# A change to a kernel

A Trainium2 kernel in Tile. Each change is traced through the code before it is run; then its result is given, and at the end why.

## The inputs

From the reference program:

~~~python
D_MODEL = 2048
BATCH = 1
SEQ = 512
DEPTH = 1
BRANCH_W = D_MODEL // 2
HEAD_DIM = 128
N_HEADS_A = BRANCH_W // HEAD_DIM
DH_A = HEAD_DIM // 2
DV_A = HEAD_DIM
N_HEADS_B = BRANCH_W // HEAD_DIM
N_KV_B = N_HEADS_B // 4
GROUP_B = N_HEADS_B // N_KV_B
DH_B = HEAD_DIM
ROPE_THETA = 10000.0
GRID_W = 64
Q_BLOCK = 128
EPS = 1e-6
COL_SIZES = (
    N_HEADS_A * 2 * DH_A,
    N_HEADS_A * 2 * DH_A,
    N_HEADS_A * DV_A,
    BRANCH_W,
    N_HEADS_B * DH_B,
    N_KV_B * DH_B,
    N_KV_B * DH_B,
    BRANCH_W,
    D_MODEL,
    D_MODEL,
)
COL_TOTAL = int(sum(COL_SIZES))
SPLIT_POINTS = tuple(int(c) for c in np.cumsum(COL_SIZES)[:-1])
kernel_name = "hybrid_gated_diffattn_axialgqa_block"
_drawn_inputs = setup_inputs
def setup_inputs(seed: int = 0) -> dict:
    key = jax.random.key(seed)
    ks = jax.random.split(key, 16)
    f32 = jnp.float32
    x = jax.random.normal(ks[0], (BATCH, SEQ, D_MODEL), f32)
    norm_g = 1.0 + 0.01 * jax.random.normal(ks[1], (DEPTH, D_MODEL), f32)
    w_in = jax.random.normal(ks[2], (DEPTH, D_MODEL, COL_TOTAL), f32) * D_MODEL ** -0.5
    lambda_q1 = 0.1 * jax.random.normal(ks[3], (DEPTH, DH_A), f32)
    lambda_k1 = 0.1 * jax.random.normal(ks[4], (DEPTH, DH_A), f32)
    lambda_q2 = 0.1 * jax.random.normal(ks[5], (DEPTH, DH_A), f32)
    lambda_k2 = 0.1 * jax.random.normal(ks[6], (DEPTH, DH_A), f32)
    subln_g = 1.0 + 0.01 * jax.random.normal(ks[7], (DEPTH, DV_A), f32)
    q_norm_g = 1.0 + 0.01 * jax.random.normal(ks[8], (DEPTH, DH_B), f32)
    k_norm_g = 1.0 + 0.01 * jax.random.normal(ks[9], (DEPTH, DH_B), f32)
    w_out_a = jax.random.normal(ks[10], (DEPTH, BRANCH_W, D_MODEL), f32) * BRANCH_W ** -0.5
    w_out_b = jax.random.normal(ks[11], (DEPTH, BRANCH_W, D_MODEL), f32) * BRANCH_W ** -0.5
    w_o = jax.random.normal(ks[12], (DEPTH, D_MODEL, D_MODEL), f32) * D_MODEL ** -0.5
    final_g = 1.0 + 0.01 * jax.random.normal(ks[13], (D_MODEL,), f32)
    return {"x": x, "norm_g": norm_g, "w_in": w_in,
            "lambda_q1": lambda_q1, "lambda_k1": lambda_k1,
            "lambda_q2": lambda_q2, "lambda_k2": lambda_k2,
            "subln_g": subln_g, "q_norm_g": q_norm_g, "k_norm_g": k_norm_g,
            "w_out_a": w_out_a, "w_out_b": w_out_b, "w_o": w_o, "final_g": final_g}
def setup_inputs(seed=0):
    import zlib
    import numpy as np
    out = dict(_drawn_inputs(seed))
    spreads = {}
    factors = {'norm_g': 8.0,
     'lambda_q1': 8.0,
     'lambda_k1': 5.961,
     'lambda_q2': 8.0,
     'lambda_k2': 2.728,
     'subln_g': 8.0,
     'q_norm_g': 8.0,
     'k_norm_g': 8.0,
     'final_g': 5.551}
    for name, (base, spread) in spreads.items():
        noise = np.random.default_rng([zlib.crc32(name.encode()), seed]).standard_normal(out[name].shape)
        drawn = base * np.exp(spread * noise) if base else spread * noise
        out[name] = __import__('jax').numpy.asarray(drawn.astype(out[name].dtype))
    for name, factor in factors.items():
        out[name] = (out[name] * factor).astype(out[name].dtype)
    return out
~~~

## The kernel

This version passes the check below. Parts that the changes do not touch are left out, as marked.

~~~python
import math
from contextlib import ExitStack
import numpy as np
import concourse.bass as bass
import concourse.tile as tile
from concourse import mybir
from concourse._compat import with_exitstack
from concourse.masks import make_identity
F32 = mybir.dt.float32
F32R = mybir.dt.float32r
AF = mybir.ActivationFunctionType
ALU = mybir.AluOpType
AX = mybir.AxisListType
P = 128
D = 2048
S = 512
NT = S // P
NK = D // P
BW = 1024
EPS = 1e-6
LAM_INIT = 0.2
GRID_W = 64
O_QA, O_KA, O_VA, O_ZA, O_QB, O_KB, O_VB, O_ZB, O_GA, O_GB = (
    0, 1024, 2048, 3072, 4096, 5120, 5376, 5632, 6656, 8704,
)
COLS = 10752
B_KA, B_QA, B_VA, B_KB, B_VB, B_QB, V_ALL = 0, 8, 16, 24, 26, 28, 36
COLUMN = {
    first + i: c0 + i * P
    for first, n, c0 in ((B_KA, 8, O_KA), (B_QA, 8, O_QA), (B_VA, 8, O_VA), (B_KB, 2, O_KB), (B_VB, 2, O_VB), (B_QB, 8, O_QB))
    for i in range(n)
}
STRASSEN_BLOCKS = [(16, 17, 18, 19), (20, 21, 22, 23), (24, 25, 26, 27), (28, 29, 30, 31)]
FILL_BLOCKS = [(32, 33), (2, 10), (3, 11), (34, 35), (4, 12), (5, 13), (6, 14), (7, 15)]
HEADS = "B0 B1 A0 B2 B3 B4 B5 A1 A2 B6 B7 A3 A4 A5 A6 A7".split()
WIDE = "0125"
FILL_FIRST = 6
FILLS = "141 141 131 131 030 021 032 142 121 350 121 131 332 331 222 232".split()
@with_exitstack
def hybrid_block_kernel(
    ctx: ExitStack,
    tc: tile.TileContext,
    x, norm_g, w_in, lq1, lk1, lq2, lk2, subln_g, q_norm_g, k_norm_g,
    w_out_a, w_out_b, w_o, final_g, cos_a, sin_a, cos_b, sin_b, out,
):
    nc = tc.nc
    const = ctx.enter_context(tc.tile_pool(name="const", bufs=1))
    dram = ctx.enter_context(tc.tile_pool(name="dram", bufs=1, space=bass.MemoryType.DRAM))
    ps_pool = ctx.enter_context(tc.tile_pool(name="ps", bufs=1, space=bass.MemoryType.PSUM))
    banks = {}
    def share_banks(**kw):
        banks.update(kw)
    def bank(kind, shape):
        ring = banks[kind]
        ring.append(ring.pop(0))
        return ps_pool.tile([P, *shape], F32, name=kind, tag=f"bank{ring[-1]}")
    def acc_tile(*shape):
        return bank("acc", shape)
    def aux(*shape):
        return bank("aux", shape or (S,))
    wraw = ctx.enter_context(tc.tile_pool(name="wraw", bufs=1))
    wp = ctx.enter_context(tc.tile_pool(name="wp", bufs=3))
    ident = const.tile([P, P], F32, name="ident")
    make_identity(nc, ident)
    neg_half = const.tile([P, 4], F32, name="neg_half")
    nc.vector.memset(neg_half, -0.5)
    eps_t = const.tile([P, 1], F32, name="eps_t")
    nc.vector.memset(eps_t, EPS)
    sub_g, nlam = (const.tile([P, 1], F32, name=n) for n in ("sub_g", "nlam"))
    lsum = const.tile([P, 2], F32, name="lsum")
    ones = const.tile([P, P], F32R, name="ones")
    ones_f = const.tile([P, P], F32, name="ones_f")
    nc.vector.memset(ones_f, 1.0 / P)
    nc.vector.tensor_copy(out=ones, in_=ones_f)
    def rsqrt_pool(dst, ss, mul, add, n):
        nc.gpsimd.tensor_scalar(out=dst, in0=ss, scalar1=mul, scalar2=add, op0=ALU.mult, op1=ALU.add)
        nc.gpsimd.tensor_tensor(out=dst, in0=dst, in1=neg_half[:, :n], op=ALU.pow)
    def hi_lo(hi, lo, src):
        nc.scalar.copy(out=hi, in_=src)
        nc.vector.tensor_tensor(out=lo, in0=src, in1=hi.bitcast(F32), op=ALU.subtract)
    slots = [f"w_raw{i}" for i in range(8)]
    turn = [0]
    def raw_tile(slot, shape, dtype=F32):
        return wraw.tile([P, *shape], dtype, name="w_raw", tag=slots[slot])
    def split_w(raw, free=None):
        shape = list(raw.shape)
        if free is None:
            hi = wp.tile(shape, F32R, name="w_hi", tag="w_hi")
            lo = wp.tile(shape, F32R, name="w_lo", tag="w_lo")
        else:
            hi, lo = (raw_tile(free + i, shape[1:], F32R) for i in range(2))
        hi_lo(hi, lo, raw)
        return hi, lo
    def load_w(w, pieces, kc, step):
        raw = raw_tile(turn[0] % 8, (step, sum(n for _, n in pieces)))
        turn[0] += 1
        at = 0
        for c0, n in pieces:
            nc.sync.dma_start(
                out=raw[:, :, at:at + n],
                in_=w[kc * P:(kc + step) * P, c0:c0 + n].rearrange("(k p) n -> p k n", p=P),
            )
            at += n
        return raw
    def stream_steps(w, pieces, nk, natural, act, done, order=None, early=None, halves=False):
        width = sum(n for _, n in pieces)
        step = 1024 // width
        order = order or list(range(0, nk, step))
        cols = width // P
        if natural:
            per = S // width
            units = [(t // per, slice(t % per * width, t % per * width + width), slice(None), (t,),
                      t % per == 0, t % per == per - 1) for t in range(NT)]
        elif halves:
            per = 1
            units = [(c, slice(h * 256, h * 256 + 256), slice(c * P, c * P + P), (h,), h == 0, h == 1)
                     for h in range(2) for c in range(cols)]
        else:
            per = 1
            units = [(c, slice(None), slice(c * P, c * P + P), (), True, True) for c in range(cols)]
        acc = [acc_tile(S) for _ in range(units[-1][0] + 1)]
        group = 2 if halves else 1
        for at in range(0, nk // step, group):
            kcs = order[at:at + group]
            ws = [split_w((early or {}).get(kc) or load_w(w, pieces, kc, step)) for kc in kcs]
            for u in range(2):
                part = units[u * len(units) // 2:(u + 1) * len(units) // 2]
                for kc, (hi, lo) in zip(kcs, ws):
                    for b, place, sl, what, first, last in part:
                        for k in range(step):
                            ah, al = act(kc + k, *what)
                            wh, wl = hi[:, k, sl], lo[:, k, sl]
                            ops = ((ah, wh), (ah, wl), (al, wh)) if natural else ((wh, ah), (wl, ah), (wh, al))
                            for i, (l, r) in enumerate(ops):
                                nc.tensor.matmul(out=acc[b][:, place], lhsT=l, rhs=r,
                                                 start=first and kc == order[0] and k == 0 and i == 0,
                                                 stop=last and kc == order[-1] and k == step - 1 and i == 2)
                        if kc == order[-1] and last:
                            done(b * per, acc[b])
                    yield
    def stream(*args, **kw):
        for _ in stream_steps(*args, **kw):
            pass
    def strassen(w, c_left, c_right, act, natural, tmp, done, tail=None, before={}):
        H = NK // 2
        def load(slot, half, c0):
            tiles = []
            for p in range(2):
                r = raw_tile(slot * 2 + p, (4, 256))
                row = (half * H + p * 4) * P
                nc.sync.dma_start(out=r, in_=w[row:row + 4 * P, c0:c0 + 256].rearrange("(k p) n -> p k n", p=P))
                tiles.append(r)
            return tiles
        def sub(dst, x0, x1):
            for d, u, v in zip(dst, x0, x1):
                nc.vector.tensor_tensor(out=d, in0=u, in1=v, op=ALU.subtract)
        def product(name, b, by_row=False, parts=None):
            if name in before:
                before[name]()
            ps = [acc_tile(256) for _ in range(2)] if by_row else acc_tile(2, 256)
            ah, al = act[name]
            parts = parts or {}
            steps = [(p, u) for p in range(2) for u in range(2)]
            if by_row:
                steps = [(p, u) for u in range(2) for p in range(2)]
            for n, (p, u) in enumerate(steps):
                if p not in parts:
                    parts[p] = split_w(b[p])
                hi, lo = parts[p]
                sl = slice(u * P, (u + 1) * P)
                for k in range(4):
                    kk = p * 4 + k
                    if natural:
                        ops = ((ah[:, kk, sl], hi[:, k, :]), (al[:, kk, sl], hi[:, k, :]),
                               (ah[:, kk, sl], lo[:, k, :]))
                    else:
                        ops = ((hi[:, k, sl], ah[:, kk, :]), (hi[:, k, sl], al[:, kk, :]),
                               (lo[:, k, sl], ah[:, kk, :]))
                    for i, (l, r) in enumerate(ops):
                        nc.tensor.matmul(out=ps[u] if by_row else ps[:, u, :], lhsT=l, rhs=r,
                                         start=n % (2 if by_row else 4) == 0 and k == 0 and i == 0,
                                         stop=n % 2 == 1 and (by_row or n == 3) and k == 3 and i == 2)
            return ps
        def plus(dst, ps, sb):
            nc.vector.tensor_tensor(out=dst, in0=ps, in1=sb, op=ALU.add)
            return dst
        b11 = load(0, 0, c_left)
        b21 = load(2, 1, c_left)
        b12 = load(1, 0, c_right)
        b22 = load(3, 1, c_right)
        p1 = product("a11", b11)
        u = tmp()
        nc.scalar.copy(out=u, in_=p1)
        p2 = product("a12", b21)
        sub(b11, b12, b11)
        p5 = product("s1", b11)
        done(0, 0, p2, u)
        sub(b11, b22, b11)
        p6 = product("s2", b11)
        plus(u, p6, u)
        t = plus(tmp(), p5, u)
        sub(b12, b22, b12)
        if tail:
            p4 = product("s4", b22)
            tail(u, p5, t)
            done(0, 1, p4, None)
        p3 = product("s3", b12)
        sub(b21, b21, b11)
        if tail:
            parts = {0: split_w(b21[0])}
            parts[1] = split_w(b21[1], 6)
            done(1, 1, p3, None)
            done(1, 0, product("a22", b21, True, parts), None)
        else:
            plus(u, p3, u)
            done(1, 1, p5, u)
            done(0, 1, product("s4", b22), t)
            done(1, 0, product("a22", b21), u)
        o = [slots[2 * i:2 * i + 2] for i in range(4)]
        slots[:] = o[1] + o[0] + o[3] + o[2]
    zg = dram.tile([2 * BW, S], F32, name="zg")
    gg = dram.tile([2 * D, S], F32, name="gg")
    og = dram.tile([2 * BW, S], F32, name="og")
    yg = dram.tile([D, S], F32, name="yg")
    pv = dram.tile([V_ALL, P, NT, P], F32, name="pv")
    def quarter(pool, name):
        return tuple(pool.tile([P, 8, 256], F32R, name=name + e, tag=name + e) for e in "hl")
    xa = ctx.enter_context(tc.tile_pool(name="xa", bufs=1))
    xw = [[xa.tile([P, 2, 8, 256], F32R, name=f"a{k + 1}{e}", tag=f"a{k + 1}{e}") for e in "hl"] for k in range(2)]
    xq = {f"a{t + 1}{k + 1}": tuple(v[:, t] for v in xw[k]) for t in range(2) for k in range(2)}
    def x_act(k, t):
        sl = slice(t % 2 * P, t % 2 * P + P)
        return tuple(v[:, k % 8, sl] for v in xq["a" + str(1 + t // 2) + str(1 + k // 8)])
    written = {}
    def keep_cols(blocks, t0, nt, v):
        for i, b in enumerate(blocks):
            written[b] = written.get(b, 0) + nt
            nc.sync.dma_start(out=pv[b, :, t0:t0 + nt, :], in_=v[:, :, i * P:(i + 1) * P])
    def column_pieces(blocks):
        pieces = []
        for b in blocks:
            if pieces and sum(pieces[-1]) == COLUMN[b]:
                pieces[-1] = (pieces[-1][0], pieces[-1][1] + P)
            else:
                pieces.append((COLUMN[b], P))
        return pieces
    def plain_cols(blocks, place, **kw):
        per = NT // len(blocks)
        def kept(t0, ps):
            o = place()
            nc.scalar.copy(out=o, in_=ps)
            keep_cols(blocks, t0, per, o.rearrange("p (t n) -> p t n", t=per))
        return stream_steps(w_in, column_pieces(blocks), NK, True, x_act, kept, **kw)
    def plain_rows(blocks, place, **kw):
        def kept(c, ps):
            o = place()
            nc.scalar.copy(out=o, in_=ps)
            written[blocks[c]] = NT
            nc.sync.dma_start(out=pv[blocks[c]].rearrange("p t n -> p (t n)"), in_=o)
        def act(k, half=None):
            return tuple(v[:, :, k % 8, :] if half is None else v[:, half, k % 8, :] for v in xw[k // 8])
        return stream_steps(w_in, column_pieces(blocks), NK, False, act, kept, **kw)
    share_banks(acc=[0, 1, 2, 3], aux=[4, 5, 6, 7])
    with tc.tile_pool(name="xs", bufs=1) as xs:
        for n in ("s1", "s2", "s3"):
            xq[n] = quarter(xs, n)
        sq = xs.tile([P, D], F32, name="sq", tag="s4h")
        with tc.tile_pool(name="xn", bufs=1) as xn:
            grow = xn.tile([NK, P], F32, name="grow")
            nc.sync.dma_start(out=grow, in_=norm_g.rearrange("o (c p) -> (o c) p", p=P))
            xt = xn.tile([P, NT, D], F32, name="xt")
            first = {}
            for t in range(NT):
                for i in range(2):
                    c = slice(i * (D // 2), (i + 1) * (D // 2))
                    nc.sync.dma_start(out=xt[:, t, c], in_=x[t * P:(t + 1) * P, c])
                if t == 1:
                    blocks = [B_KA, B_KA + 1, B_QA, B_QA + 1]
                    first = {kc: load_w(w_in, column_pieces(blocks), kc, 2) for kc in (0, 8)}
            gn = xn.tile([P, NK], F32, name="gn")
            ps = aux()
            nc.tensor.transpose(out=ps[:, :NK], in_=grow, identity=ident[:NK, :NK])
            nc.vector.tensor_copy(out=gn, in_=ps[:, :NK])
            for t in range(NT):
                ss = xn.tile([P, 2], F32, name="ss", tag="ss", bufs=4)
                for i in range(2):
                    c = slice(i * (D // 2), (i + 1) * (D // 2))
                    nc.scalar.activation(out=sq[:, c], in_=xt[:, t, c], func=AF.Square, accum_out=ss[:, i:i + 1])
                r = xn.tile([P, 1], F32, name="r", tag="r", bufs=4)
                nc.gpsimd.tensor_tensor(out=r, in0=ss[:, 0:1], in1=ss[:, 1:2], op=ALU.add)
                rsqrt_pool(r, r, 1.0 / D, EPS, 1)
                for c in (slice(0, 512), slice(512, 1024)):
                    v = xt[:, t].rearrange("p (k c) -> p k c", k=2)[:, :, c]
                    nc.vector.tensor_scalar(out=v, in0=v, scalar1=r, scalar2=None, op0=ALU.mult)
            xq["s4"] = quarter(xs, "s4")
            def turned_in(kp):
                v = xt.rearrange("p (t j) (k c) -> p t j k c", j=2, k=2)
                return v[:, :, :, :, kp * P:kp * P + 256]
            def x_quarters(kp):
                halves = [slice(0, 1), slice(1, 2)] if kp == 0 else [slice(0, 2)]
                tiles = [(kh, k) for kh in range(2) for k in range(kp, kp + 2)]
                ps = {i: aux(2, 256) for i in tiles}
                for th in halves:
                    for kh, k in tiles:
                        c = kh * 8 + k
                        for t in range(th.start * 2, th.stop * 2):
                            nc.tensor.transpose(out=ps[kh, k][:, t // 2, t % 2 * P:t % 2 * P + P],
                                                in_=xt[:, t, c * P:c * P + P], identity=ident)
                        hi, lo = (v[:, th, k, :] for v in xw[kh])
                        src, g = ps[kh, k][:, th, :], gn[:, c:c + 1]
                        nc.scalar.mul(out=hi, in_=src, mul=g)
                        nc.vector.scalar_tensor_tensor(out=lo, in0=src, scalar=g, in1=hi.bitcast(F32),
                                                       op0=ALU.mult, op1=ALU.subtract)
                for kh, k in tiles:
                    c = kh * 8 + k
                    nc.scalar.mul(out=turned_in(kp)[:, :, k - kp, kh, :], in_=ps[kh, k], mul=gn[:, c:c + 1])
            def x_sums(names):
                for kp in range(0, 8, 2):
                    a11, a12, a21, a22 = (turned_in(kp)[:, t, :, k, :] for t in range(2) for k in range(2))
                    for name in names:
                        dst, u, v, op = {"s1": (a22, a21, a22, ALU.add), "s2": (a22, a22, a11, ALU.subtract),
                                         "s4": (a12, a12, a22, ALU.subtract),
                                         "s3": (a21, a11, a21, ALU.subtract)}[name]
                        nc.vector.tensor_tensor(out=dst, in0=u, in1=v, op=op)
                        hi, lo = (q[:, kp:kp + 2, :] for q in xq[name])
                        hi_lo(hi, lo, dst)
                    yield
            def early():
                return xn.tile([P, 2, 256], F32, name="early", tag="early", bufs=2)
            start = plain_rows(blocks, lambda: early().rearrange("p a b -> p (a b)"), early=first, halves=True,
                               order=[k for kp in range(0, 8, 2) for k in (kp, 8 + kp)])
            sums = x_sums(("s1", "s2"))
            x_quarters(0)
            for kp in range(0, 8, 2):
                for n in range(3 if kp == 6 else 4):
                    next(start)
                    if n == 0 and kp < 6:
                        x_quarters(kp + 2)
                next(sums)
            for _ in start:
                pass
            def project(blocks, tmp, result, **kw):
                def kept(th, ch, ps, sb):
                    v = result(ps)
                    nc.vector.tensor_tensor(out=v, in0=ps, in1=sb, op=ALU.add)
                    if v is not ps:
                        keep_cols(blocks[ch * 2:ch * 2 + 2], th * 2, 2, v)
                strassen(w_in, COLUMN[blocks[0]], COLUMN[blocks[2]], xq, True, tmp, kept, **kw)
            results = []
            def in_xt(ps):
                results.append(ps)
                return ps if len(results) == 1 else xt[:, len(results) % 4, :S].rearrange("p (a b) -> p a b", a=2)
            def late_sums():
                for _ in x_sums(("s4", "s3")):
                    pass
                v = xt[:, 1, :S].rearrange("p (a b) -> p a b", a=2)
                nc.scalar.copy(out=v, in_=results[0])
                keep_cols(STRASSEN_BLOCKS[0][:2], 0, 2, v)
            project(STRASSEN_BLOCKS[0], early, in_xt, before={"s2": late_sums})
        with tc.tile_pool(name="sp", bufs=6) as sp:
            def tmp():
                return sp.tile([P, 2, 256], F32, name="kept", tag="kept")
            for blocks in STRASSEN_BLOCKS[1:]:
                project(blocks, tmp, lambda ps: tmp())
            nc.sync.dma_start(out=sub_g, in_=subln_g.rearrange("o p -> p o"))
            nc.vector.tensor_scalar(out=sub_g, in0=sub_g, scalar1=LAM_INIT - 1.0, scalar2=None, op0=ALU.mult)
            lam4, lprod = (sp.tile([P, n, 64], F32, name="lam", tag="kept") for n in (4, 2))
            for i, v in enumerate((lq1, lk1, lq2, lk2)):
                nc.sync.dma_start(out=lam4[:, i, :], in_=v.broadcast_to([P, 64]))
            for i in range(2):
                nc.vector.tensor_tensor(out=lprod[:, i, :], in0=lam4[:, 2 * i, :], in1=lam4[:, 2 * i + 1, :], op=ALU.mult)
            nc.vector.tensor_reduce(out=lsum, in_=lprod, axis=AX.X, op=ALU.add)
            nc.scalar.activation(out=lsum, in_=lsum, func=AF.Exp)
            nc.vector.tensor_tensor(out=nlam, in0=lsum[:, 1:2], in1=lsum[:, 0:1], op=ALU.subtract)
            nc.vector.tensor_scalar(out=nlam, in0=nlam, scalar1=-LAM_INIT, scalar2=None, op0=ALU.add)
            for c0, n, func, dst in ((O_ZA, BW, AF.Silu, zg[0:BW]), (O_ZB, BW, AF.Silu, zg[BW:]),
                                     (O_GA, D, AF.Sigmoid, gg[0:D]), (O_GB, D, AF.Sigmoid, gg[D:])):
                for g in range(0, n, S):
                    def gate(th, ch, ps, sb, g=g, func=func, dst=dst):
                        v = tmp()
                        nc.vector.tensor_tensor(out=v, in0=ps, in1=sb, op=ALU.add)
                        nc.scalar.activation(out=v, in_=v, func=func)
                        row = g + ch * 256
                        nc.sync.dma_start(
                            out=dst[row:row + 256, th * 256:th * 256 + 256].rearrange("(c p) t -> p c t", p=P),
                            in_=v)
                    strassen(w_in, c0 + g, c0 + g + 256, xq, False, tmp, gate)
    share_banks(acc=[4, 5], aux=[6, 7, 0, 1, 2, 3])
    ap = ctx.enter_context(ExitStack())
    at = ap.enter_context(tc.tile_pool(name="at", bufs=2))
    atc = ap.enter_context(tc.tile_pool(name="atc", bufs=1))
    tc.keep_in_program_order(nc.scalar.preload_act_table_set("natural_log_exp_and_others"))
    ca, sa = (atc.tile([P, S], F32, name=n) for n in ("ca", "sa"))
    for tl, src in ((ca, cos_a), (sa, sin_a)):
        nc.sync.dma_start(out=tl, in_=src)
    tabs = []
    def b_tables():
        for nm, src in (("q", q_norm_g), ("k", k_norm_g)):
            g = at.tile([P, P], F32, name="g_" + nm, tag="z", bufs=2)
            nc.sync.dma_start(out=g, in_=src.broadcast_to([P, P]))
            tcb = atc.tile([P, NT, P], F32, name=f"tc_{nm}")
            tsb = atc.tile([P, NT, P], F32, name=f"ts_{nm}")
            nc.sync.dma_start(out=tcb, in_=cos_b.rearrange("(t p) c -> p t c", p=P))
            nc.sync.dma_start(out=tsb, in_=sin_b.rearrange("(t p) c -> p t c", p=P))
            gv = g.rearrange("p (h r j) -> p h r j", h=2, r=2)
            engine = nc.vector if nm == "q" else nc.gpsimd
            for t in range(NT):
                engine.tensor_tensor(out=tcb[:, t, :], in0=tcb[:, t, :], in1=g, op=ALU.mult)
                ov = tsb[:, t, :].rearrange("p (h r j) -> p h r j", h=2, r=2)
                for r in range(2):
                    engine.tensor_tensor(out=ov[:, :, r, :], in0=ov[:, :, r, :],
                                         in1=gv[:, :, 1 - r, :], op=ALU.mult)
            tabs.append((tcb, tsb))
    def load_rows(src, row, tag, bufs):
        g = at.tile([P, S], F32, name="rows", tag=tag, bufs=bufs)
        nc.sync.dma_start(out=g, in_=src[row * P:(row + 1) * P, :])
        return g
    def load_block(b, n="cols"):
        assert written[b] == NT
        v = at.tile([P, NT, P], F32, name=n, tag="cols", bufs=6)
        nc.sync.dma_start(out=v, in_=pv[b])
        return v
    def load_roped(b):
        assert written[b] == NT
        src = pv[b].rearrange("p t n -> p (t n)")
        v = at.tile([P, S], F32, name="cols", tag="cols", bufs=6)
        o = at.tile([P, S], F32, name="other", tag="rope2", bufs=2)
        nc.sync.dma_start(out=v, in_=src)
        for i in range(0, P, 32):
            j = i ^ 32
            nc.sync.dma_start(out=o[i:i + 32], in_=src[j:j + 32])
        nc.vector.tensor_tensor(out=o, in0=o, in1=sa, op=ALU.mult)
        nc.vector.tensor_tensor(out=v, in0=v, in1=ca, op=ALU.mult)
        nc.vector.tensor_tensor(out=v, in0=v, in1=o, op=ALU.add)
        return v
    def scale_rows(v, r, light):
        if light:
            nc.scalar.mul(out=v, in_=v, mul=r)
        else:
            nc.vector.tensor_scalar(out=v, in0=v, scalar1=r, scalar2=None, op0=ALU.mult)
    def rope_b(v, tab, mul, add):
        sq = at.tile([P, P], F32, name="bsq", tag="bsq", bufs=1)
        ss = at.tile([P, NT], F32, name="ssb", tag="ssb", bufs=4)
        for t in range(NT):
            nc.scalar.activation(out=sq, in_=v[:, t, :], func=AF.Square, accum_out=ss[:, t:t + 1])
        rsqrt_pool(ss, ss, mul, add, NT)
        t2 = at.tile([P, NT, P], F32, name="rope2", tag="rope2", bufs=2)
        tcb, tsb = tab
# ... lines 449 to 452 left out
        nc.vector.tensor_tensor(out=v, in0=v, in1=tcb, op=ALU.mult)
        nc.vector.tensor_tensor(out=v, in0=v, in1=t2, op=ALU.add)
        return ss
    def softmax_exp(sps, e, ssum, scale=1.0):
        nmax = at.tile([P, 1], F32, name="nmax", tag="nmax", bufs=4)
        nc.vector.tensor_reduce(out=nmax, in_=sps, axis=AX.X, op=ALU.max, negate=True)
        if scale != 1.0:
            nc.vector.tensor_tensor(out=nmax, in0=nmax, in1=scale, op=ALU.mult)
        nc.scalar.activation(out=e, in_=sps, func=AF.Exp, bias=nmax, scale=scale, accum_out=ssum)
    def p_tile():
        return at.tile([P, S], F32, name="p", tag="p", bufs=4)
    def turned(v):
        tp = aux()
        for t in range(NT):
            nc.tensor.transpose(out=tp[:, t * P:(t + 1) * P], in_=v[:, t, :], identity=ident)
        return tp
    def split_block(b, pool, name):
        v = load_block(b, name)
        h, l = (pool.tile([P, NT, P], F32R, name=name + e, tag=name + e, bufs=1) for e in "hl")
        hi_lo(h, l, v)
        return h, l
    class Head:
        def double(self):
            pass
        def turn_p(self):
            self.pt = []
            for j in range(NT):
                tp = aux()
                for i in range(NT):
                    nc.tensor.transpose(out=tp[:, i * P:(i + 1) * P],
                                        in_=self.p[i][:, j * P:(j + 1) * P], identity=ident)
                ph = at.tile([P, S], F32R, name="ph", tag="ph", bufs=4)
                pl = at.tile([P, S], F32R, name="pl", tag="pl", bufs=4)
                hi_lo(ph, pl, tp)
                self.pt.append((ph, pl))
        def attend(self):
            o = aux()
            vh, vl = self.v
            for j, (ph, pl) in enumerate(self.pt):
                for i, (l, r) in enumerate(((vh[:, j], ph), (vl[:, j], ph), (vh[:, j], pl))):
                    nc.tensor.matmul(out=o, lhsT=l, rhs=r, start=j == 0 and i == 0,
                                     stop=j == NT - 1 and i == 2)
            return o
    class HeadA(Head):
        def __init__(self, hd):
            self.hd = hd
        def prepare(self):
            self.k, self.q = load_roped(B_KA + self.hd), load_roped(B_QA + self.hd)
        def double(self):
            self.kd = [at.tile([P, S], F32, name="kd", tag="kd", bufs=2) for _ in range(2)]
            for half in range(2):
                for d in range(2):
                    nc.sync.dma_start(out=self.kd[half][d * 64:d * 64 + 64], in_=self.k[half * 64:half * 64 + 64])
        def turn(self):
            q = self.q
            self.ops = []
            for half in range(2):
                src, oth = slice(half * 64, half * 64 + 64), slice(64 - half * 64, P - half * 64)
                kh = at.tile([P, S], F32R, name="kh", tag="kh")
                kl = at.tile([P, S], F32R, name="kl", tag="kl")
                hi_lo(kh, kl, self.kd[half])
                qs = at.tile([P, S], F32R, name="qs", tag="qs")
                nc.scalar.mul(out=qs[src], in_=q[src], mul=0.125)
                nc.vector.scalar_tensor_tensor(out=qs[oth], in0=q[src], scalar=0.125,
                                               in1=qs[src].bitcast(F32), op0=ALU.mult, op1=ALU.subtract)
                self.ops.append((qs, kh, kl))
            self.v = split_block(B_VA + self.hd, at, "va")
            self.z = load_rows(zg, self.hd, "z", 2)
            self.p = []
        def scores(self, i):
            sl = slice(i * P, (i + 1) * P)
            ssum = at.tile([P, 2], F32, name="ssum", tag="ssum")
            es = []
            for half in range(2):
# ... lines 527 to 530 left out
                e = p_tile() if half == 0 else at.tile([P, S], F32, name="e2", tag="e2")
                softmax_exp(sp, e, ssum[:, half:half + 1])
                es.append(e)
            rs = at.tile([P, 2], F32, name="rs", tag="rs")
# ... lines 535 to 540 left out
        def finish(self):
            ops = self.attend()
            self.o = at.tile([P, S], F32, name="o", tag="o", bufs=1)
            sq = at.tile([P, S], F32, name="osq", tag="y0", bufs=1)
            nc.scalar.activation(out=sq, in_=ops, func=AF.Square)
            nc.scalar.copy(out=self.o, in_=ops)
            self.sq = [at.tile([P, S], F32R, name="sq" + e, tag="sq" + e, bufs=1) for e in "hl"]
            hi_lo(*self.sq, sq)
        def norm(self):
# ... lines 550 to 552 left out
            y0 = at.tile([P, S], F32, name="y0", tag="y0", bufs=1)
            nc.scalar.activation(out=y0, in_=ms, func=AF.Ln, bias=eps_t)
            nc.scalar.activation(out=y0, in_=y0, func=AF.Exp, scale=-0.5)
            y1 = at.tile([P, S], F32, name="y1", tag="sqh", bufs=1)
# ... lines 557 to 563 left out
    class HeadB(Head):
        def __init__(self, hd):
            self.hd, self.light = hd, str(hd) in WIDE
        def prepare(self):
            self.q = load_block(B_QB + self.hd)
            if not tabs:
                b_tables()
            self.r = rope_b(self.q, tabs[0], 1.0, P * EPS)
            g = self.hd // 4
            if g not in kv:
                kv[g] = load_block(B_KB + g)
                r = rope_b(kv[g], tabs[1], 1.0 / P, EPS)
                for t in range(NT):
                    scale_rows(kv[g][:, t, :], r[:, t:t + 1], False)
        def turn(self):
            g = self.hd // 4
            if not isinstance(kv[g], tuple):
                k = tuple(atc.tile([P, S], F32R, name="kb" + e, tag="kb" + e) for e in "hl")
                hi_lo(*k, turned(kv[g]))
                kv[g] = k, split_block(B_VB + g, atc, "vb")
            self.k, self.v = kv[g]
            self.qt = at.tile([P, S], F32R, name="qh", tag="kh"), at.tile([P, S], F32R, name="ql", tag="kl")
            hi_lo(*self.qt, turned(self.q))
            self.z = load_rows(zg, 8 + self.hd, "z", 2)
            self.p = []
        def scores(self, i):
# ... lines 590 to 595 left out
            ssum = at.tile([P, 2], F32, name="ssum", tag="ssum")
            softmax_exp(sp, e, ssum[:, 0:1], self.r[:, i:i + 1])
            rs = at.tile([P, 2], F32, name="rs", tag="rs")
# ... lines 599 to 601 left out
        def finish(self):
            o = self.attend()
            nc.vector.tensor_tensor(out=self.z, in0=o, in1=self.z, op=ALU.mult)
            keep_og(8 + self.hd, self.z)
        def norm(self):
            pass
    ogq, kept_og, split_og = {}, set(), set()
    def og_tiles(half):
        ogq[half] = tuple(xa.tile([P, 8, S], F32R, name=f"og{half}{e}", tag=f"a{half + 1}{e}") for e in "hl")
    def og_act(k):
        return tuple(v[:, k % 8, :] for v in ogq[k // 8])
    def keep_og(k, v):
        if k // 8 in ogq:
            hi_lo(*og_act(k), v)
            split_og.add(k)
        else:
            nc.sync.dma_start(out=og[k * P:(k + 1) * P, :], in_=v)
            kept_og.add(k)
    def og_split(most=2 * BW):
        for k in sorted(kept_og - split_og):
            if most and k // 8 in ogq:
                hi_lo(*og_act(k), load_rows(og, k, "z", 2))
                split_og.add(k)
                most -= 1
    def fill_steps(blocks, **kw):
        def place():
            return at.tile([P, S], F32, name="kq", tag="kq")
        return (plain_rows if blocks[0] < B_VA else plain_cols)(blocks, place, **kw)
    def fillers():
        for blocks in FILL_BLOCKS[:-1]:
# ... lines 632 to 639 left out
            def yb_done(c, ps, n=n):
                j = c * 8 + n
                g = load_rows(gg, NK + j, "kq", 2)
                nc.vector.tensor_tensor(out=g, in0=ps, in1=g, op=ALU.mult)
                nc.sync.dma_start(out=yg[j * P:(j + 1) * P, :], in_=g)
# ... lines 645 to 653 left out
    def fill(n):
        for _ in range(n):
            next(filler, None)
# ... lines 657 to 691 left out
    share_banks(acc=list(banks["aux"] + banks["acc"]), aux=[])
    mp = ctx.enter_context(tc.tile_pool(name="mp", bufs=1))
    mq = {n: quarter(mp, n) for n in ("a11", "a12", "a22", "s1", "s2")}
    for n, e in (("s3", "h"), ("s4", "l")):
        m = xa.tile([P, 2, 8, 256], F32R, name="m" + n, tag="a2" + e)
        mq[n] = m[:, 0], m[:, 1]
    with tc.tile_pool(name="ya", bufs=1) as yp:
        def row(src, j, tag):
            g = yp.tile([P, S], F32, name="rows", tag=tag, bufs=2)
            nc.sync.dma_start(out=g, in_=src[j * P:(j + 1) * P, :])
            return g
        for n in range(4):
            mg = yp.tile([P, 4, S], F32, name="mg", tag="mg")
            def ya_done(c, ps, n=n, mg=mg):
                j = c // 2 * 8 + n * 2 + c % 2
                g = row(gg, j, "g")
                yb = row(yg, j, "yb")
                with tc.high_priority() if n == 3 else ExitStack():
                    nc.vector.tensor_tensor(out=g, in0=ps, in1=g, op=ALU.mult)
                    nc.vector.tensor_tensor(out=mg[:, c, :], in0=g, in1=yb, op=ALU.add)
# ... lines 712 to 715 left out
            s = yp.tile([P, 2, 256], F32, name="ms", tag="ms")
            s3 = yp.tile([P, 2, 256], F32, name="ms3", tag="ms3")
# ... lines 718 to 720 left out
            def put(name, b=b, m_sums=m_sums):
                src, first = m_sums[name]
                if first:
                    o, u, v, op = first
                    nc.vector.tensor_tensor(out=o, in0=u, in1=v, op=op)
                hi_lo(mq[name][0][:, b, :], mq[name][1][:, b, :], src)
# ... lines 727 to 729 left out
        xr = [xa.tile([P, 2, D], F32, name="xr" + e, tag="a1" + e) for e in "hl"]
        for t in range(NT):
            nc.sync.dma_start(out=xr[t // 2][:, t % 2, :], in_=x[t * P:(t + 1) * P, :])
        ssf = const.tile([P, NT, 8], F32, name="ssf")
        gained = []
        def residual(th, ch, ps, sb, n, junk=None):
            c = slice(n * S + ch * 256, n * S + ch * 256 + 256)
            v = xr[th][:, :, c]
            for r in (sb, ps):
                if r is not None:
                    nc.vector.tensor_tensor(out=v, in0=r, in1=v, op=ALU.add)
            i = n * 2 + (ch + th) % 2
            for u in range(2):
                nc.scalar.activation(out=ps[:, u, :] if junk is None else junk, in_=v[:, u, :], func=AF.Square,
                                     accum_out=ssf[:, th * 2 + u, i:i + 1])
            return th, c
        def o_first(th, ch, ps, sb):
            gained.append(residual(th, ch, ps, sb, 0))
        def y_tmp():
            y_turn.append(1)
            return yp.tile([P, 2, 256], F32, name="ytmp", tag=("g", "yb")[len(y_turn) % 2], bufs=2)
        y_turn = []
        strassen(w_o, 0, 256, mq, True, y_tmp, o_first, before={k: (lambda k=k: put(k)) for k in m_sums})
    fp = ctx.enter_context(tc.tile_pool(name="fp", bufs=1))
    gf = fp.tile([P, D], F32, name="gf")
    nc.sync.dma_start(out=gf, in_=final_g.broadcast_to([P, D]))
    def gain(th, c):
        for u in range(2):
            v = xr[th][:, u, c]
            nc.gpsimd.tensor_tensor(out=v, in0=v, in1=gf[:, c], op=ALU.mult)
    for v in gained:
        gain(*v)
    def o_tmp():
        return fp.tile([P, 2, 256], F32, name="otmp", tag="otmp", bufs=4)
    part = fp.tile([P, NT], F32, name="part")
    def finish_rows(th, ch, ps, sb):
        c = slice(3 * S + ch * 256, 3 * S + ch * 256 + 256)
        rows = [(th * 2 + u, xr[th][:, u, :], ps[u] if isinstance(ps, list) else ps[:, u, :]) for u in range(2)]
        def added(t, v, p):
            nc.vector.tensor_tensor(out=v[:, c], in0=p, in1=v[:, c], op=ALU.add)
        def squares(t, v, p):
            junk = fp.tile([P, 256], F32, name="junk", tag="junk", bufs=2)
            nc.scalar.activation(out=junk, in_=v[:, c], func=AF.Square, accum_out=ssf[:, t, 7:8])
        def factor(t):
            r = fp.tile([P, 1], F32, name="fr", tag="fr", bufs=2)
            nc.gpsimd.tensor_scalar(out=r, in0=ssf[:, t, 7:8], scalar1=1.0 / D, scalar2=part[:, t:t + 1],
                                    op0=ALU.mult, op1=ALU.add)
            nc.gpsimd.tensor_tensor(out=r, in0=r, in1=neg_half[:, :1], op=ALU.pow)
            return r
        def last_gain(v, r):
            nc.vector.scalar_tensor_tensor(out=v[:, c], in0=v[:, c], scalar=r, in1=gf[:, c],
                                           op0=ALU.mult, op1=ALU.mult)
        cut = 768
        def scaled(v, r):
            nc.scalar.mul(out=v[:, :cut], in_=v[:, :cut], mul=r)
            nc.vector.tensor_scalar(out=v[:, cut:c.start], in0=v[:, cut:c.start], scalar1=r, scalar2=None, op0=ALU.mult)
        def stored(t, v, r):
            if c.stop < D:
                nc.vector.tensor_scalar(out=v[:, c.stop:], in0=v[:, c.stop:], scalar1=r, scalar2=None, op0=ALU.mult)
            for a, b in ((0, cut), (cut, D)):
                nc.sync.dma_start(out=out[t * P:(t + 1) * P, a:b], in_=v[:, a:b])
        with tc.manual_schedule(engines={mybir.EngineType.DVE, mybir.EngineType.Activation}):
# ... lines 792 to 802 left out
            else:
# ... lines 804 to 815 left out
                stored(t1, v1, r1)
    def tail(u, p5, t):
        left, right = slice(3 * S, 3 * S + 256), slice(3 * S + 256, D)
        for th, c, r in ((1, right, p5), (0, right, t), (1, right, u), (1, left, u)):
            w = xr[th][:, :, c]
            nc.vector.tensor_tensor(out=w, in0=r, in1=w, op=ALU.add)
    for n in range(1, 4):
        def o_done(th, ch, ps, sb, n=n):
# ... lines 824 to 826 left out
            junk = fp.tile([P, 256], F32, name="junk", tag="junk", bufs=2) if n == 3 else None
# ... lines 828 to 837 left out
def _tables():
    f = np.float32
    def angles(pos, dim):
        inv = (f(1.0) / (f(10000.0) ** (np.arange(0, dim, 2, dtype=f) / f(dim)))).astype(f)
        return pos.astype(f)[:, None] * inv[None, :]
    def pair(a):
        c, s = np.cos(a).astype(f), np.sin(a).astype(f)
        return np.concatenate([c, c], 1), np.concatenate([-s, s], 1)
# ... lines 846 to 849 left out
    return {"cos_a": np.tile(ca.T, (2, 1)), "sin_a": np.tile(sa.T, (2, 1)), "cos_b": np.concatenate([cr, cc], 1),
            "sin_b": np.concatenate([sr, sc], 1)}
_SHAPES = {
# ... lines 853 to 856 left out
def kernel(**inputs):
# ... lines 858 to 863 left out
    for name, a in {**given, **_tables()}.items():
        a = np.ascontiguousarray(a)
        arrays[f"in_{name}_dram"] = a
        args.append(nc.dram_tensor(f"in_{name}_dram", a.shape, mybir.dt.from_np(a.dtype), kind="ExternalInput").ap())
    o = nc.dram_tensor("out_dram", (S, D), F32, kind="ExternalOutput").ap()
# ... lines 869 to 873 left out
~~~

## The check

Each version is built for the chip and then run in the instruction-level simulator with its race detector on. The run must end, and the outputs must be finite and agree with the reference within bounds. A version can fail by a data race, a semaphore race, a deadlock, NaN or inf, wrong values, a read of memory that it has not written, or a refusal by the build. The simulator fills memory that was never written with NaN and refuses most reads of bytes that still belong to an earlier tile. Tile gives a tile its slot at its first write; tiles of one tag take their slots in the order in which the code first writes them, while other ready work may be reordered; a deadlock over slots is found when the kernel is built.

## Change 1, to the kernel above

~~~diff
--- before.py
+++ after.py
@@ -30,7 +30,8 @@
     for first, n, c0 in ((B_KA, 8, O_KA), (B_QA, 8, O_QA), (B_VA, 8, O_VA), (B_KB, 2, O_KB), (B_VB, 2, O_VB), (B_QB, 8, O_QB))
     for i in range(n)
 }
-STRASSEN_BLOCKS = [(16, 17, 18, 19), (20, 21, 22, 23), (24, 25, 26, 27), (28, 29, 30, 31)]
+STRASSEN_BLOCKS = [(16, 17, 18, 19), (28, 29, 30, 31)]
+WIDE_BLOCKS = [tuple(range(20, 28))]
 FILL_BLOCKS = [(32, 33), (2, 10), (3, 11), (34, 35), (4, 12), (5, 13), (6, 14), (7, 15)]
 HEADS = "B0 B1 A0 B2 B3 B4 B5 A1 A2 B6 B7 A3 A4 A5 A6 A7".split()
 WIDE = "0125"
@@ -46,14 +47,19 @@
     nc = tc.nc
     const = ctx.enter_context(tc.tile_pool(name="const", bufs=1))
     dram = ctx.enter_context(tc.tile_pool(name="dram", bufs=1, space=bass.MemoryType.DRAM))
-    ps_pool = ctx.enter_context(tc.tile_pool(name="ps", bufs=1, space=bass.MemoryType.PSUM))
     banks = {}
+    ps_pools = ctx.enter_context(ExitStack())
     def share_banks(**kw):
         banks.update(kw)
+    def new_banks(kind):
+        ps_pools.close()
+        banks["pool"] = kind, ps_pools.enter_context(
+            tc.tile_pool(name="ps" + kind, bufs=1, space=bass.MemoryType.PSUM))
     def bank(kind, shape):
         ring = banks[kind]
         ring.append(ring.pop(0))
-        return ps_pool.tile([P, *shape], F32, name=kind, tag=f"bank{ring[-1]}")
+        unit, pool = banks["pool"]
+        return pool.tile([P, *shape], F32, name=kind, tag=f"{unit}{ring[-1]}")
     def acc_tile(*shape):
         return bank("acc", shape)
     def aux(*shape):
@@ -79,6 +85,7 @@
         nc.scalar.copy(out=hi, in_=src)
         nc.vector.tensor_tensor(out=lo, in0=src, in1=hi.bitcast(F32), op=ALU.subtract)
     slots = [f"w_raw{i}" for i in range(8)]
+    wide_slots = [f"w_wide{i}" for i in range(16)]
     turn = [0]
     def raw_tile(slot, shape, dtype=F32):
         return wraw.tile([P, *shape], dtype, name="w_raw", tag=slots[slot])
@@ -218,11 +225,67 @@
             done(1, 0, product("a22", b21), u)
         o = [slots[2 * i:2 * i + 2] for i in range(4)]
         slots[:] = o[1] + o[0] + o[3] + o[2]
+    def strassen_wide(w, left, right, act, tmp, done):
+        H = NK // 2
+        def load(q, half, pieces):
+            tiles = []
+            for p in range(4):
+                r = wide.tile([P, 2, S], F32, name="w_raw", tag=wide_slots[q * 4 + p])
+                row, at = (half * H + p * 2) * P, 0
+                for c0, n in pieces:
+                    nc.sync.dma_start(out=r[:, :, at:at + n],
+                                      in_=w[row:row + 2 * P, c0:c0 + n].rearrange("(k p) n -> p k n", p=P))
+                    at += n
+                tiles.append(r)
+            return tiles
+        def sub(dst, x0, x1):
+            for d, u, v in zip(dst, x0, x1):
+                nc.vector.tensor_tensor(out=d, in0=u, in1=v, op=ALU.subtract)
+        def product(name, b):
+            ps = acc_tile(2, S)
+            ah, al = act[name]
+            for p in range(4):
+                hi, lo = split_w(b[p])
+                for u in range(2):
+                    sl = slice(u * P, (u + 1) * P)
+                    for k in range(2):
+                        kk = p * 2 + k
+                        ops = (ah[:, kk, sl], hi[:, k, :]), (al[:, kk, sl], hi[:, k, :]), (ah[:, kk, sl], lo[:, k, :])
+                        for i, (l, r) in enumerate(ops):
+                            nc.tensor.matmul(out=ps[:, u, :], lhsT=l, rhs=r, start=kk == 0 and i == 0,
+                                             stop=kk == H - 1 and i == 2)
+            return ps
+        def plus(dst, ps, sb):
+            nc.vector.tensor_tensor(out=dst, in0=ps, in1=sb, op=ALU.add)
+            return dst
+        b11, b21 = load(0, 0, left), load(2, 1, left)
+        b12, b22 = load(1, 0, right), load(3, 1, right)
+        p1 = product("a11", b11)
+        u = tmp()
+        nc.scalar.copy(out=u, in_=p1)
+        p2 = product("a12", b21)
+        sub(b11, b12, b11)
+        p5 = product("s1", b11)
+        done(0, 0, p2, u)
+        sub(b11, b22, b11)
+        p6 = product("s2", b11)
+        plus(u, p6, u)
+        t = plus(tmp(), p5, u)
+        sub(b12, b22, b12)
+        p3 = product("s3", b12)
+        sub(b21, b21, b11)
+        done(1, 1, p3, t)
+        plus(u, p3, u)
+        done(0, 1, product("s4", b22), t)
+        done(1, 0, product("a22", b21), u)
+        o = [wide_slots[4 * i:4 * i + 4] for i in range(4)]
+        wide_slots[:] = o[1] + o[0] + o[3] + o[2]
     zg = dram.tile([2 * BW, S], F32, name="zg")
     gg = dram.tile([2 * D, S], F32, name="gg")
     og = dram.tile([2 * BW, S], F32, name="og")
     yg = dram.tile([D, S], F32, name="yg")
     pv = dram.tile([V_ALL, P, NT, P], F32, name="pv")
+    a21_kept = dram.tile([2, P, 8, 256], F32R, name="a21_kept")
     def quarter(pool, name):
         return tuple(pool.tile([P, 8, 256], F32R, name=name + e, tag=name + e) for e in "hl")
     xa = ctx.enter_context(tc.tile_pool(name="xa", bufs=1))
@@ -260,6 +323,7 @@
         def act(k, half=None):
             return tuple(v[:, :, k % 8, :] if half is None else v[:, half, k % 8, :] for v in xw[k // 8])
         return stream_steps(w_in, column_pieces(blocks), NK, False, act, kept, **kw)
+    new_banks("bank")
     share_banks(acc=[0, 1, 2, 3], aux=[4, 5, 6, 7])
     with tc.tile_pool(name="xs", bufs=1) as xs:
         for n in ("s1", "s2", "s3"):
@@ -340,12 +404,16 @@
             for _ in start:
                 pass
             def project(blocks, tmp, result, **kw):
+                n = len(blocks) // 2
                 def kept(th, ch, ps, sb):
                     v = result(ps)
                     nc.vector.tensor_tensor(out=v, in0=ps, in1=sb, op=ALU.add)
                     if v is not ps:
-                        keep_cols(blocks[ch * 2:ch * 2 + 2], th * 2, 2, v)
-                strassen(w_in, COLUMN[blocks[0]], COLUMN[blocks[2]], xq, True, tmp, kept, **kw)
+                        keep_cols(blocks[ch * n:ch * n + n], th * 2, 2, v)
+                if n == 2:
+                    strassen(w_in, COLUMN[blocks[0]], COLUMN[blocks[2]], xq, True, tmp, kept, **kw)
+                else:
+                    strassen_wide(w_in, column_pieces(blocks[:n]), column_pieces(blocks[n:]), xq, tmp, kept)
             results = []
             def in_xt(ps):
                 results.append(ps)
@@ -357,6 +425,20 @@
                 nc.scalar.copy(out=v, in_=results[0])
                 keep_cols(STRASSEN_BLOCKS[0][:2], 0, 2, v)
             project(STRASSEN_BLOCKS[0], early, in_xt, before={"s2": late_sums})
+        new_banks("pair")
+        share_banks(acc=[2, 3, 0, 1], aux=[])
+        for i, v in enumerate(xw[0]):
+            nc.sync.dma_start(out=a21_kept[i], in_=v[:, 1])
+        places = [v[:, 1, i * 4:i * 4 + 4, :].bitcast(F32).rearrange("p a (b c) -> p (a b c)", b=1)
+                  .rearrange("p (a c) -> p a c", a=2) for v in xw[0] for i in range(2)]
+        def wide_tmp():
+            places.append(places.pop(0))
+            return places[-1]
+        with tc.tile_pool(name="wide", bufs=1) as wide:
+            for blocks in WIDE_BLOCKS:
+                project(blocks, wide_tmp, lambda ps: wide_tmp())
+        for i, v in enumerate(xw[0]):
+            nc.sync.dma_start(out=v[:, 1], in_=a21_kept[i])
         with tc.tile_pool(name="sp", bufs=6) as sp:
             def tmp():
                 return sp.tile([P, 2, 256], F32, name="kept", tag="kept")
@@ -385,6 +467,7 @@
                             out=dst[row:row + 256, th * 256:th * 256 + 256].rearrange("(c p) t -> p c t", p=P),
                             in_=v)
                     strassen(w_in, c0 + g, c0 + g + 256, xq, False, tmp, gate)
+    new_banks("bank")
     share_banks(acc=[4, 5], aux=[6, 7, 0, 1, 2, 3])
     ap = ctx.enter_context(ExitStack())
     at = ap.enter_context(tc.tile_pool(name="at", bufs=2))
~~~

### Trace

1. The diff, hunk by hunk.
- Constants: `STRASSEN_BLOCKS` keeps blocks 16-19 and 28-31. `WIDE_BLOCKS` takes 20-27 in one call.
- PSUM: the single `ps_pool` becomes a pool reopened by `new_banks`, with tags `bank{i}` or `pair{i}`.
- `wide_slots`: 16 new tag names.
- `strassen_wide`: a new routine, with 16 raw tiles `[P, 2, S]`, products in `acc_tile(2, S)` and matmul outputs `ps[:, u, :]`.
- `a21_kept`: a DRAM tile `[2, P, 8, 256]`.
- First `new_banks("bank")`, before the xs pool opens.
- `project`: `n = len(blocks) // 2` chooses the routine.
- After xn closes: `new_banks("pair")`, ring `[2, 3, 0, 1]`, `v[:, 1]` of both `xw[0]` tiles saved to DRAM, `places` viewing those bytes, pool `wide` opened, then the save copied back.
- Before the attention part: `new_banks("bank")` again.

2. Block indices. `tuple(range(20, 28))` gives n = 4, with left 20-23 and right 24-27. Blocks 20-23 are B_VA+4..7, columns 2560-3071, one piece (2560, 512). Blocks 24, 25 are B_KB (5120, 5248) and 26, 27 are B_VB (5376, 5504), and `sum(pieces[-1]) == COLUMN[b]` joins them into (5120, 512). Each side is 512 wide, which fills `r[:, :, at:at + n]`. Row ranges for p = 0, 1, 3 and half = 1 start at 1024, 1280 and 1792, so the last ends at 2048. In bounds. `keep_cols(blocks[ch * n:ch * n + n], th * 2, 2, v)` writes four blocks by two row tiles from a 512-wide result; with th = 0 and 1, `written` reaches 4 for each block.

3. Are the Strassen sums still right with the changed order? u = p1; done(0,0) gives p2 + p1; u = p1 + p6; t = p5 + p1 + p6. `done(1, 1, p3, t)` is p3 + p5 + p1 + p6, the same sum as the old p5 + (p3 + u). Then `plus(u, p3, u)` yields p1 + p6 + p3 for quarter (1,0), and quarter (0,1) adds p4 to t. The b operands go b12-b11, then b22-that, then b22-b12, then b21-b11, as in `strassen`. The algebra agrees.

4. PSUM. `acc_tile(2, S)` is 2 x 512 x 4 = 4096 bytes, two banks; four `pair` tags fill eight banks exactly. Each `ps[:, u, :]` is one 2 KiB bank. Do the interleaved u = 0 and u = 1 groups clear each other's written-bits? The PSUM page of the Trainium skill puts the cleared zone at the bank of the output, and the two groups sit in different banks. The group opens at kk = 0 and closes at kk = 7 (p = 3, k = 1). p1 takes pair 3 of the rotated ring? The ring code is `ring.append(ring.pop(0))` and then `ring[-1]`, so the first is 2, then 3, 0, 1; that label is corrected to pair 2. The fifth product, p3, returns to pair 2, whose p1 was already copied into u. In bounds, and ordered by the slot.

5. The a21 bytes. `xw[0]` holds a11 (index 0) and a21 (index 1); `xq["a22"]` comes from `xw[1]`. Does the wide routine read a21? Its product names are a11, a12, s1, s2, s3, s4, a22, so no. `places` has four views, each `v[:, 1, i*4:i*4+4, :]`, 4 x 256 = 1024 fp32 reshaped to `[P, 2, 512]`. The calls are u, result(0,0), t, result(1,1), then result(0,1), result(1,0). Call five reuses place 0, which is u, while u is still needed by `done(1, 0, product("a22", b21), u)`. Is u overwritten?

6. The order of the rotation decides it. `wide_tmp` calls: 1 is u (place 0); 2 is the (0,0) result (place 1); 3 is t (place 2); 4 is the (1,1) result (place 3); 5 is the (0,1) result, place 0, which is u. `plus(u, p3, u)` wrote u before call 5, and call 5's `tensor_tensor(out=v, in0=ps, in1=sb)` writes p4 + t into u's bytes. Call 6 takes place 1, and its `in1=sb` is u: it reads p4 + t in place of p1 + p6 + p3. Quarter (1,0), for th = 1 and ch = 0, rows 256-511 of blocks 20-23, becomes p7 + p4 + p5 + p1 + p6. These are views of one tile, so no slot guards them; Tile orders the accesses in program order, and the value read is the overwritten one. That is finite and wrong in the V rows of four A heads, if the kernel gets as far as running.

7. SBUF space, since a 16-tag pool was added. Open when `wide` is opened, per partition: wraw is 8 tags of 4 x 256 x 4 = 4096 bytes, 32768. wp is two tags, three buffers, 4096 each, 24576. xa is four tiles of 2 x 8 x 256 x 4 = 16384, 65536. xs is s1 to s4, h and l, eight tags of 8192, 65536. Together 188416 bytes, before const. `wide` adds 16 tags of 2 x 512 x 4 = 4096, 65536. The sum is 253952 bytes, 248 KiB.

8. Is there relief? xn (about 37 KiB) closed before, and sp opens after. But `wraw`, `wp` and `xa` are entered on `ctx`, and xs is still open around the block; the diff closes none of them. Could the old pools have left this much room? Formerly the peak here was 188416 + xt 32768 + early 4096 + grow 512 and a little, near 221 KiB. The SBUF page of the Trainium skill gives 224 KiB active per partition, 229376 bytes. 253952 exceeds that by 24576 even with const and any reserve at zero. Without wraw's 32768 the sum would be 221184, but the strassen slots in wraw remain allocated for the later `strassen` calls.

9. The remaining places. The save and restore are plain `nc.sync` copies of F32R to F32R, with no cast; a21_kept is written whole before it is read. The DVE subtractions and additions have SBUF or one PSUM input, which is legal. In the later gate part, `acc_tile(2, 256)` fits in a 4 KiB pair slot. How the builder takes closing a PSUM pool under open SBUF pools is not shown, and nothing rests on it.

10. Weighing. Two faults: step 6 is certain wrong values at run time; step 7 is an allocation that exceeds the physical partition by at least 24 KiB, which comes up at build, before any instruction runs. The forecast is therefore a refusal for lack of SBUF space, with the overwritten u as what a run would meet next.

Verdict before the run: the build refuses it (chance of passing: 2 in 100).

### Result

The version was refused by the build.

~~~text
ValueError: only gpsimd can initiate dmas that cast (dtypes that differ, or float32r to float32r), but attempted to cast in_=AP(tensor=Tile(name='a1h_91', shape=VecI64([128, 2, 8, 256]), dtype=dt.float32r, base_partition=0, manual_sbuf_range=None, manual_base_name=None, donated_from=None), offset=2048, ap=[[4096, 128], [256, 8], [1, 256]], const_val=None, runtime_checks=(), dep_tracking_offset=None) to out=AP(tensor=Tile(name='a21_kept_87', shape=VecI64([2, 128, 8, 256]), dtype=dt.float32r, base_partition=0, manual_sbuf_range=None, manual_base_name=None, donated_from=None), offset=0, ap=[[2048, 128], [256, 8], [1, 256]], const_val=None, runtime_checks=(), dep_tracking_offset=None)
  line 953, in kernel: hybrid_block_kernel(tc, *args, o)
  line 431, in hybrid_block_kernel: nc.sync.dma_start(out=a21_kept[i], in_=v[:, 1])
~~~

## Trying a fix

The message names the save of `v[:, 1]`: `a1h_91` and `a21_kept_87` are both float32r, a pair that the builder counts as a cast and allows only on gpsimd. The change declared `a21_kept` F32R and put save and restore on `nc.sync`; the restore has the same slip. The repair moves F32 bits both ways, then lets a VectorE copy write the restored bytes as F32R. That avoids a gpsimd DMA; the original peak is about 222 KiB. Step 7 stands: 253952 bytes exceed 229376. Eight `w_raw` slots lie idle and have the same 4096 bytes, so reusing them brings 221184. Step 6 stands: call five overwrites u. Doing quarter (1,0) first makes that write u's last, elementwise use; quarter (0,1) then takes place 1.

~~~diff
--- before.py
+++ after.py
@@ -86,5 +86,5 @@
         nc.vector.tensor_tensor(out=lo, in0=src, in1=hi.bitcast(F32), op=ALU.subtract)
     slots = [f"w_raw{i}" for i in range(8)]
-    wide_slots = [f"w_wide{i}" for i in range(16)]
+    wide_slots = slots + [f"w_wide{i}" for i in range(8)]
     turn = [0]
     def raw_tile(slot, shape, dtype=F32):
@@ -231,5 +231,6 @@
             tiles = []
             for p in range(4):
-                r = wide.tile([P, 2, S], F32, name="w_raw", tag=wide_slots[q * 4 + p])
+                tag = wide_slots[q * 4 + p]
+                r = (wraw if tag in slots else wide).tile([P, 2, S], F32, name="w_raw", tag=tag)
                 row, at = (half * H + p * 2) * P, 0
                 for c0, n in pieces:
@@ -277,6 +278,6 @@
         done(1, 1, p3, t)
         plus(u, p3, u)
+        done(1, 0, product("a22", b21), u)
         done(0, 1, product("s4", b22), t)
-        done(1, 0, product("a22", b21), u)
         o = [wide_slots[4 * i:4 * i + 4] for i in range(4)]
         wide_slots[:] = o[1] + o[0] + o[3] + o[2]
@@ -286,5 +287,5 @@
     yg = dram.tile([D, S], F32, name="yg")
     pv = dram.tile([V_ALL, P, NT, P], F32, name="pv")
-    a21_kept = dram.tile([2, P, 8, 256], F32R, name="a21_kept")
+    a21_kept = dram.tile([2, P, 8, 256], F32, name="a21_kept")
     def quarter(pool, name):
         return tuple(pool.tile([P, 8, 256], F32R, name=name + e, tag=name + e) for e in "hl")
@@ -429,5 +430,5 @@
         share_banks(acc=[2, 3, 0, 1], aux=[])
         for i, v in enumerate(xw[0]):
-            nc.sync.dma_start(out=a21_kept[i], in_=v[:, 1])
+            nc.sync.dma_start(out=a21_kept[i], in_=v[:, 1].bitcast(F32))
         places = [v[:, 1, i * 4:i * 4 + 4, :].bitcast(F32).rearrange("p a (b c) -> p (a b c)", b=1)
                   .rearrange("p (a c) -> p a c", a=2) for v in xw[0] for i in range(2)]
@@ -439,5 +440,6 @@
                 project(blocks, wide_tmp, lambda ps: wide_tmp())
         for i, v in enumerate(xw[0]):
-            nc.sync.dma_start(out=v[:, 1], in_=a21_kept[i])
+            nc.sync.dma_start(out=v[:, 1].bitcast(F32), in_=a21_kept[i])
+            nc.vector.tensor_copy(out=v[:, 1], in_=v[:, 1].bitcast(F32))
         with tc.tile_pool(name="sp", bufs=6) as sp:
             def tmp():
~~~

Both transfers become F32 to F32, and the copy back to F32R rounds values that are already rounded, so a21 returns unchanged. The wide part needs 221184 bytes plus the constants, less than the earlier peak with xt and `early`. No live temporary is overwritten any more. What remains open is whether the build accepts plain F32 results inside an F32R tile that matmuls also read, and the reshaping of `places`. The chance is better than even. Chance of passing: 73 in 100.

The patched version was refused by the build.

~~~text
DOES NOT COMPILE: [INTERNAL_ERROR] [NCC_INLA001] Unhandled exception with message: === BIR verification failed ===
Reason: Instruction output is consumed by FP32r matmult I-222 but is not rounded to FP32r
Instruction: I-1353
Opcode: TensorCopy
Instruction Source: (TensorCopy: I-1353)Source Kernel "kernel:"File "kernel.py",line 266
Output index: 0
Argument AP:
Access Pattern: [[4096,128],[1,1024]]
Offset: 2048
Memory Location: {a1h_91}@SB<0,60320>(128x16384)#Internal DebugInfo: <a1h_91||[128, 2, 8, 256]>
[cut]
~~~

### A second try, on top of the first

The first fault is gone; a second one that it hid now shows. The message names a TensorCopy that writes `a1h_91` at offset 2048, 1024 elements: place 0, the F32 view of a21 that takes the first product. Matmult I-222 reads that memory location as FP32r, so this TensorCopy must round, and the two products kept there must not be rounded. The `places` line of the change sets this off. The temporaries need tiles that no FP32r matmul reads. With the constants, 60320 - 57344 = 2976 bytes, 224160 are used, which leaves room for one 4096-byte tile: u. Subtracting b11 from b21 before p6 frees the four b11 slots once p6 has split them. The (0,0) sum waits until then, p2 staying in pair 3. a21 then needs no save.

~~~diff
--- before.py
+++ after.py
@@ -268,12 +268,12 @@
         sub(b11, b12, b11)
         p5 = product("s1", b11)
+        sub(b11, b22, b11)
+        sub(b21, b21, b11)
+        p6 = product("s2", b11)
         done(0, 0, p2, u)
-        sub(b11, b22, b11)
-        p6 = product("s2", b11)
         plus(u, p6, u)
         t = plus(tmp(), p5, u)
         sub(b12, b22, b12)
         p3 = product("s3", b12)
-        sub(b21, b21, b11)
         done(1, 1, p3, t)
         plus(u, p3, u)
@@ -287,5 +287,4 @@
     yg = dram.tile([D, S], F32, name="yg")
     pv = dram.tile([V_ALL, P, NT, P], F32, name="pv")
-    a21_kept = dram.tile([2, P, 8, 256], F32, name="a21_kept")
     def quarter(pool, name):
         return tuple(pool.tile([P, 8, 256], F32R, name=name + e, tag=name + e) for e in "hl")
@@ -429,17 +428,13 @@
         new_banks("pair")
         share_banks(acc=[2, 3, 0, 1], aux=[])
-        for i, v in enumerate(xw[0]):
-            nc.sync.dma_start(out=a21_kept[i], in_=v[:, 1].bitcast(F32))
-        places = [v[:, 1, i * 4:i * 4 + 4, :].bitcast(F32).rearrange("p a (b c) -> p (a b c)", b=1)
-                  .rearrange("p (a c) -> p a c", a=2) for v in xw[0] for i in range(2)]
+        wide_turn = []
         def wide_tmp():
-            places.append(places.pop(0))
-            return places[-1]
+            n = len(wide_turn) % 6
+            wide_turn.append(n)
+            tag = "w_u" if n == 0 else wide_slots[(n - 1) % 4]
+            return (wraw if tag in slots else wide).tile([P, 2, S], F32, name="wtmp", tag=tag)
         with tc.tile_pool(name="wide", bufs=1) as wide:
             for blocks in WIDE_BLOCKS:
                 project(blocks, wide_tmp, lambda ps: wide_tmp())
-        for i, v in enumerate(xw[0]):
-            nc.sync.dma_start(out=v[:, 1].bitcast(F32), in_=a21_kept[i])
-            nc.vector.tensor_copy(out=v[:, 1], in_=v[:, 1].bitcast(F32))
         with tc.tile_pool(name="sp", bufs=6) as sp:
             def tmp():
~~~

No F32 write reaches a tile that a matmul reads. The space is 224160 + 4096 = 228256 of 229376 bytes, a tight but sufficient margin. The temporaries take b11's slots in the order (0,0), t, (1,1), (1,0), then (0,1) in the first again, while t keeps the second and u its own tile. Pair 3 is read before p7 claims it, so no slot cycle appears. The remaining risk is a later fault still hidden behind the build. Chance of passing: 83 in 100.

The patched version passed the check.

The run confirms the patch as a whole: it builds and passes; it was not run on a chip, and no hunk was tested alone. It cures both refusals by keeping a21 in place. It gives up the save and restore; the (0,0) sum and its write-out now wait for p6's splits.

"about 222 KiB": with 2976 bytes of constants the peak is nearly 224. "the two products kept there": the places took sums and results too.

## Why change 1 failed

The Trainium skill's DMA page decides the save: a float32r source is read as float32, so a float32r destination always casts, and casts belong to GpSimd. Before the change the printed sync DMAs moved F32 tiles only.

The second rule is the build's own: what a TensorCopy writes into a tile that an FP32r matmul consumes must be written rounded. Before the change a21 was written only by engine instructions with `F32R` outputs.

On a chip. The build refuses this version, so no program exists and nothing reaches a chip.

The trace in hindsight. The refusal was forecast by a wrong cause: step 7's lack of SBUF space, carried into step 10. Step 9 looked at the guilty lines and is false: "plain `nc.sync` copies of F32R to F32R, with no cast". Step 5 counted the bytes of `places` without asking whether F32 results may be written there.

The space sum recounts: 188416 + 65536 = 253952, which is 24576 above 229376. No run tested a version of that size. Step 6 also recounts, but no run reached the simulator with u overwritten.

The patched version meets both: eight wide slots reuse `w_raw` tags, for 228256 bytes with the constants, and u has its own tag `w_u`.

To carry over. When a change saves or restores float32r tiles by DMA, check the issuing queue first: float32r to float32r counts as a cast, which only gpsimd may initiate. When it borrows part of a tile that an FP32r matmul reads, check next that each TensorCopy or addition that writes into that tile rounds to float32r; an F32 view for temporaries does not. A separate F32 tile that later takes the same slot is no such writer: the kernel puts `xr` under the tags `a1h` and `a1l`.
